# A change to a kernel

A Trainium2 kernel in Tile. Each change is traced through the code before it is run; then its result is given, and at the end why.

## The reference

~~~python
import math
import jax, jax.numpy as jnp
from jax import lax
import numpy as np
D_MODEL = 1024
BATCH = 1
SEQ = 2048
DEPTH = 1
GLA_HEADS = 4
GLA_DK = 64
GLA_DV = 128
GLA_QK_WIDTH = GLA_HEADS * GLA_DK
GLA_WIDTH = GLA_HEADS * GLA_DV
GATE_RANK = 16
GATE_NORMALIZER = 16.0
CHUNK = 64
CONV_WIDTH = D_MODEL // 2
CONV_GROUPS = 8
CONV_K = 3
MIX_WIDTH = GLA_WIDTH + CONV_WIDTH
D_FF = int(math.ceil(8 * D_MODEL / 3 / 256) * 256)
NORM_EPS = 1e-6
COL_Q = GLA_QK_WIDTH
COL_K = GLA_QK_WIDTH
COL_V = GLA_WIDTH
COL_G = GLA_WIDTH
COL_A = GATE_RANK
COL_CB = CONV_WIDTH
COL_CC = CONV_WIDTH
COL_CH = CONV_WIDTH
IN_COLS = COL_Q + COL_K + COL_V + COL_G + COL_A + COL_CB + COL_CC + COL_CH
kernel_name = "hymba_gla_shortconv_block"
def rmsnorm(x, g):
    xf = x.astype(jnp.float32)
    y = xf * lax.rsqrt(jnp.mean(xf * xf, axis=-1, keepdims=True) + NORM_EPS)
    return (y * g.astype(jnp.float32)).astype(x.dtype)
def gla_chunked(q, k, v, log_a):
    bsz, seq, heads, dk = q.shape
    dv = v.shape[-1]
    n_chunks = seq // CHUNK
    def to_chunks(t):
        return t.astype(jnp.float32).reshape(bsz, n_chunks, CHUNK, heads, t.shape[-1]).transpose(1, 0, 3, 2, 4)
    q, k, v, log_a = to_chunks(q), to_chunks(k), to_chunks(v), to_chunks(log_a)
    b = jnp.cumsum(log_a, axis=-2)
    b_last = b[..., -1:, :]
    q_i = q * jnp.exp(b)
    k_i = k * jnp.exp(-b)
    k_s = k * jnp.exp(b_last - b)
    causal = jnp.tril(jnp.ones((CHUNK, CHUNK), dtype=bool))
    scores = jnp.einsum('nbhck,nbhsk->nbhcs', q_i, k_i)
    scores = jnp.where(causal, scores, 0.0)
    o_intra = jnp.einsum('nbhcs,nbhsv->nbhcv', scores, v)
    chunk_kv = jnp.einsum('nbhsk,nbhsv->nbhkv', k_s, v)
    chunk_decay = jnp.exp(b_last[..., 0, :])
    def step(state, inp):
        dec, kv_c = inp
        return dec[..., None] * state + kv_c, state
    state0 = jnp.zeros((bsz, heads, dk, dv), jnp.float32)
    _, state_prev = lax.scan(step, state0, (chunk_decay, chunk_kv))
    o_inter = jnp.einsum('nbhck,nbhkv->nbhcv', q_i, state_prev)
    o = o_intra + o_inter
    return o.transpose(1, 0, 3, 2, 4).reshape(bsz, seq, heads, dv)
def causal_depthwise_conv(u, w):
    seq = u.shape[1]
    u_pad = jnp.pad(u, ((0, 0), (CONV_K - 1, 0), (0, 0)))
    y = w[0] * u_pad[:, 0:seq]
    for j in range(1, CONV_K):
        y = y + w[j] * u_pad[:, j:j + seq]
    return y
def setup_inputs(seed: int = 0) -> dict:
    key = jax.random.key(seed)
    ks = jax.random.split(key, 16)
    f32 = jnp.float32
    n = lambda k, shape, scale: (jax.random.normal(k, shape, f32) * scale)
    return {
        "x": n(ks[0], (BATCH, SEQ, D_MODEL), 1.0),
        "norm1_g": 1.0 + n(ks[1], (DEPTH, D_MODEL), 0.02),
        "w_in": n(ks[2], (DEPTH, D_MODEL, IN_COLS), D_MODEL ** -0.5),
        "w_gate_up": n(ks[3], (DEPTH, GATE_RANK, GLA_QK_WIDTH), GATE_RANK ** -0.5),
        "b_gate": n(ks[4], (DEPTH, GLA_QK_WIDTH), 0.01),
        "gla_norm_g": 1.0 + n(ks[5], (DEPTH, GLA_DV), 0.02),
        "conv_w": n(ks[6], (DEPTH, CONV_K, CONV_WIDTH), CONV_K ** -0.5),
        "w_out": n(ks[7], (DEPTH, MIX_WIDTH, D_MODEL), MIX_WIDTH ** -0.5),
        "norm2_g": 1.0 + n(ks[8], (DEPTH, D_MODEL), 0.02),
        "w_ffn_gate": n(ks[9], (DEPTH, D_MODEL, D_FF), D_MODEL ** -0.5),
        "w_ffn_up": n(ks[10], (DEPTH, D_MODEL, D_FF), D_MODEL ** -0.5),
        "w_ffn_down": n(ks[11], (DEPTH, D_FF, D_MODEL), D_FF ** -0.5),
        "norm_f_g": 1.0 + n(ks[12], (D_MODEL,), 0.02),
    }
def reference(x, norm1_g, w_in, w_gate_up, b_gate, gla_norm_g, conv_w, w_out,
              norm2_g, w_ffn_gate, w_ffn_up, w_ffn_down, norm_f_g):
    bsz, seq, _ = x.shape
    splits = np.cumsum([COL_Q, COL_K, COL_V, COL_G, COL_A, COL_CB, COL_CC])
    for l in range(DEPTH):
        h = rmsnorm(x, norm1_g[l])
        proj = h @ w_in[l]
        p_q, p_k, p_v, p_g, p_a, c_b, c_c, c_h = jnp.split(proj, splits, axis=-1)
        q = p_q.reshape(bsz, seq, GLA_HEADS, GLA_DK) * (GLA_DK ** -0.5)
        k = p_k.reshape(bsz, seq, GLA_HEADS, GLA_DK)
        v = p_v.reshape(bsz, seq, GLA_HEADS, GLA_DV)
        gate_logits = (p_a @ w_gate_up[l] + b_gate[l]).astype(jnp.float32)
        log_a = (jax.nn.log_sigmoid(gate_logits) / GATE_NORMALIZER).reshape(bsz, seq, GLA_HEADS, GLA_DK)
        o = gla_chunked(q, k, v, log_a)
        o = rmsnorm(o, gla_norm_g[l]).astype(x.dtype)
        o = o * jax.nn.silu(p_g.reshape(bsz, seq, GLA_HEADS, GLA_DV))
        o_gla = o.reshape(bsz, seq, GLA_WIDTH)
        u = c_c * c_h
        o_conv = c_b * causal_depthwise_conv(u, conv_w[l])
        mixed = jnp.concatenate([o_gla, o_conv], axis=-1) @ w_out[l]
        x = x + mixed
        h2 = rmsnorm(x, norm2_g[l])
        ffn = (jax.nn.silu(h2 @ w_ffn_gate[l]) * (h2 @ w_ffn_up[l])) @ w_ffn_down[l]
        x = x + ffn
    return rmsnorm(x, norm_f_g)
_drawn_inputs = setup_inputs
def setup_inputs(seed=0):
    import zlib
    import numpy as np
    out = dict(_drawn_inputs(seed))
    spreads = {}
    factors = {'b_gate': 8.0, 'gla_norm_g': 6.834, 'norm2_g': 4.98, 'norm_f_g': 2.887}
    for name, (base, spread) in spreads.items():
        noise = np.random.default_rng([zlib.crc32(name.encode()), seed]).standard_normal(out[name].shape)
        drawn = base * np.exp(spread * noise) if base else spread * noise
        out[name] = __import__('jax').numpy.asarray(drawn.astype(out[name].dtype))
    for name, factor in factors.items():
        out[name] = (out[name] * factor).astype(out[name].dtype)
    return out
~~~

## The kernel

This version passes the check below.

~~~python
from itertools import chain
import concourse.bass as bass
import concourse.tile as tile
from concourse import mybir
from concourse._compat import with_exitstack
from concourse.masks import make_identity
F32 = mybir.dt.float32
F32R = mybir.dt.float32r
U32 = mybir.dt.uint32
AF = mybir.ActivationFunctionType
ALU = mybir.AluOpType
PSUM = bass.MemoryType.PSUM
DRAM = bass.MemoryType.DRAM
P = 128
D = 1024
SEQ = 2048
PB = 512
NB = SEQ // PB
KD = D // P
PT = PB // P
HEADS = 4
DFF = 2816
NF = DFF // P
EPS = 1e-6
PRODUCTS = [
    ("A11", "B11"), ("S1", "T1"), ("A12", "B21"), ("S2", "T2"),
    ("S3", "T3"), ("A22", "T4"), ("S4", "B22"),
]
C_G1, C_G2, C_GF, C_BG, C_GN, C_CW = 0, 8, 16, 24, 26, 27
N_SMALL = 39
@with_exitstack
def tile_hymba_block(ctx, tc, x, xt, win, wa, wgu, wout, wffn, wdown, small, out):
    nc = tc.nc
    act, dve, pool, pe = nc.scalar, nc.vector, nc.gpsimd, nc.tensor
    def pool_of(name, bufs, **kw):
        return ctx.enter_context(tc.tile_pool(name=name, bufs=bufs, **kw))
    const = pool_of("const", 1)
    opp = pool_of("opp", 28)
    rawp = pool_of("rawp", 2)
    wqp = pool_of("wqp", 4)
    tp = pool_of("tp", 9)
    bx = pool_of("bx", 11)
    tiny = pool_of("tiny", 2)
    ps = pool_of("ps", 8, space=PSUM)
    dram = pool_of("dram", 1, space=DRAM)
    ident = const.tile([P, P], F32, name="ident")
    make_identity(nc, ident)
    ones = const.tile([P, P], F32, name="ones")
    dve.memset(ones[:], 1.0)
    mask = const.tile([P, 2, P], F32, name="mask")
    dve.memset(mask[:], 1.0)
    pool.affine_select(
        out=mask[:], in_=mask[:], compare_op=ALU.is_ge, fill=0.0, base=0,
        pattern=[[0, 2], [1, P]], channel_multiplier=-1,
    )
    one_t = ones[:, 0:1]
    sml = const.tile([P, N_SMALL], F32, name="sml")
    nc.sync.dma_start(sml[:], small)
    wgu_sb = const.tile([P, 256], F32, name="wgu_sb")
    wa_sb = const.tile([P, KD, 32], F32, name="wa_sb")
    scores = const.tile([P, HEADS, P], F32, name="scores")
    dve.memset(scores[:], 0.0)
    carry = const.tile([P, HEADS, P], F32, name="carry")
    dve.memset(carry[:], 0.0)
    state = [const.tile([P, P], F32, name=f"state{i}") for i in range(2)]
    halo = const.tile([P, 4, 2], F32, name="halo")
    dve.memset(halo[:], 0.0)
    def scratch(name, n):
        return [
            [dram.tile([P, PB], F32, name=f"{name}{b}_{i}") for i in range(n)] for b in range(NB)
        ]
    s_kq, s_d, s_v, s_g = scratch("sk", 4), scratch("sd", 2), scratch("sv", 4), scratch("sg", 4)
    s_mix, s_x1, s_act = scratch("sm", 4), scratch("sx", KD), scratch("sa", NF)
    s_gla = [dram.tile([P, HEADS, PB], F32, name=f"sgla{b}") for b in range(NB)]
    s_rb = [dram.tile([P, PB], F32, name=f"srb{b}") for b in range(NB)]
    def col(c):
        return sml[:, c : c + 1]
    def bank(name="mm"):
        return ps.tile([P, PB], F32, name=name, tag="mm")
    def tt(name):
        return tp.tile([P, PB], F32, name=name, tag="t")
    def bt(name, shape=(P, PB)):
        return bx.tile(list(shape), F32, name=name, tag="b")
    def load(dst, src):
        nc.sync.dma_start(dst, src)
    def store(dst, src):
        nc.scalar.dma_start(dst, src)
    def split(src, hi, lo):
        act.activation(hi, src, AF.Copy)
        dve.tensor_tensor(lo, src, hi.bitcast(F32), ALU.subtract)
    def rsqrt(y, v, l, y0):
        act.activation(l, v, AF.Ln)
        act.activation(y0, l, AF.Exp, scale=-0.5)
        dve.tensor_tensor(l, y0, y0, ALU.mult)
        dve.scalar_tensor_tensor(l, l, -0.5, v, ALU.mult, ALU.mult)
        dve.scalar_tensor_tensor(y, l, 1.5, y0, ALU.add, ALU.mult)
    def column_rstd(ssq, n):
        tot = bank("tot")
        pe.matmul(tot[:], ones[:], ssq[:], start=True, stop=True)
        finish_rstd(ssq, tot, n)
        return ssq
    def finish_rstd(v, tot, n):
        l, y0 = bt("l"), bt("y0")
        dve.tensor_scalar(v[:], tot[:], 1.0 / n, EPS, ALU.mult, ALU.add)
        rsqrt(v[:], v[:], l[:], y0[:])
    background = []
    pace = [0]
    def step():
        while background:
            try:
                next(background[0])
                return
            except StopIteration:
                background.pop(0)
    def tick():
        pace[0] += 1
        if pace[0] % 2 == 0:
            step()
    def drain_background(until=lambda: False):
        while background and not until():
            step()
    def split_op(src):
        o = opp.tile([P, 2, PB], F32R, name="op", tag="op")
        split(src, o[:, 0, :], o[:, 1, :])
        return o
    def build(quad):
        ops = {b: [] for _, b in PRODUCTS}
        def put(n, src):
            ops[n].append(split_op(src[:]))
        for k in range(4):
            b11 = quad(k, 0)
            put("B11", b11)
            b12 = quad(k, 1)
            t1 = bt("t1")
            pool.tensor_tensor(t1[:], b12[:], b11[:], ALU.subtract)
            put("T1", t1)
            b21 = quad(k + 4, 0)
            put("B21", b21)
            b22 = quad(k + 4, 1)
            pool.tensor_tensor(t1[:], b22[:], t1[:], ALU.subtract)
            put("T2", t1)
            pool.tensor_tensor(b12[:], b22[:], b12[:], ALU.subtract)
            put("T3", b12)
            pool.tensor_tensor(t1[:], t1[:], b21[:], ALU.subtract)
            put("T4", t1)
            put("B22", b22)
        return ops
    def build_first(quad, w):
        ops = {b: [] for _, b in PRODUCTS}
        h, o = {}, {}
        quarters = ("A11", "A12"), ("A21", "A22")
        for j in range(2):
            for r in range(2):
                o[r, j] = bank()
            for k in range(KD):
                h[k, j] = quad(k, j)
                x = split_op(h[k, j][:])
                name = ("B11", "B12")[j] if k < 4 else ("B21", "B22")[j]
                ops.setdefault(name, []).append(x)
                c = slice(k % 4 * P, (k % 4 + 1) * P)
                for r in range(2):
                    q = w[quarters[r][k // 4]]
                    pe.matmul(o[r, j][:], q[:, 0, c], x[:, 0, :], start=k == 0, stop=False)
                    pe.matmul(o[r, j][:], q[:, 0, c], x[:, 1, :], start=False, stop=False)
                    pe.matmul(o[r, j][:], q[:, 1, c], x[:, 0, :], start=False, stop=k == KD - 1)
        for k in range(4):
            t1 = bt("t1")
            b11, b12, b21, b22 = h[k, 0], h[k, 1], h[k + 4, 0], h[k + 4, 1]
            for n, y, a, b in (
                ("T1", t1, b12, b11), ("T2", t1, b22, t1), ("T3", b12, b22, b12), ("T4", t1, t1, b21)
            ):
                pool.tensor_tensor(y[:], a[:], b[:], ALU.subtract)
                ops[n].append(split_op(y[:]))
        return ops, [(r, j, o[r, j], True) for j in range(2) for r in range(2)]
    def weight_quarter(src):
        h = wqp.tile([P, 2, PB], F32R, name="wq", tag="wq")
        split(src, h[:, 0, :], h[:, 1, :])
        return h
    def raw_weights(src):
        raw = rawp.tile([P, 4, PB], F32, name="raw", tag="raw")
        load(raw[:], src)
        return raw
    def unit_weights(src):
        raw = raw_weights(src)
        a11, a12, a22, a21 = [raw[:, i, :] for i in range(4)]
        s1 = rawp.tile([P, PB], F32, name="s1", tag="s1", bufs=1)[:]
        w = {"A11": weight_quarter(a11)}
        pool.tensor_tensor(s1, a21, a22, ALU.add)
        w["S1"] = weight_quarter(s1)
        w["A12"] = weight_quarter(a12)
        pool.tensor_tensor(a21, a11, a21, ALU.subtract)
        pool.tensor_tensor(a11, s1, a11, ALU.subtract)
        w["S2"] = weight_quarter(a11)
        w["S3"] = weight_quarter(a21)
        w["A22"] = weight_quarter(a22)
        pool.tensor_tensor(a12, a12, a11, ALU.subtract)
        w["S4"] = weight_quarter(a12)
        return w
    def product_step(o, w, op, k, first):
        c = slice(k * P, (k + 1) * P)
        wh, wl = w[:, 0, c], w[:, 1, c]
        xh, xl = op[k][:, 0, :], op[k][:, 1, :]
        pe.matmul(o[:], wh, xh, start=first and k == 0, stop=False, skip_group_check=True)
        pe.matmul(o[:], wh, xl, start=False, stop=False, skip_group_check=True)
        pe.matmul(o[:], wl, xh, start=False, stop=k == 3, skip_group_check=True)
    def unit(src, ops, wide=()):
        w = unit_weights(src)
        o = [None] * 7
        def mul(i, bank_of=None):
            if i in wide:
                return
            o[i] = bank() if bank_of is None else o[bank_of]
            n, m = PRODUCTS[i]
            for k in range(4):
                product_step(o[i], w[n], ops[m], k, bank_of is None)
            tick()
        for i in wide:
            o[i] = bank()
        for k in range(4 if wide else 0):
            for i in wide:
                n, m = PRODUCTS[i]
                product_step(o[i], w[n], ops[m], k, True)
            step()
        mul(0)
        p1 = tt("p1")
        act.activation(p1[:], o[0][:], AF.Copy)
        mul(1)
        if wide:
            mul(2)
            c11 = tt("c11")
            dve.tensor_tensor(c11[:], o[2][:], p1[:], ALU.add)
        else:
            mul(2, 0)
            c11 = o[0]
        mul(3)
        u2 = tt("u2")
        dve.tensor_tensor(u2[:], o[3][:], p1[:], ALU.add)
        if wide:
            mul(4)
            dve.tensor_tensor(p1[:], u2[:], o[4][:], ALU.add)
        else:
            mul(4, 3)
            dve.tensor_tensor(p1[:], o[3][:], p1[:], ALU.add)
        c22 = tt("c22")
        dve.tensor_tensor(c22[:], o[1][:], p1[:], ALU.add)
        mul(5)
        dve.tensor_tensor(p1[:], p1[:], o[5][:], ALU.subtract)
        if wide:
            dve.tensor_tensor(u2[:], u2[:], o[1][:], ALU.add)
            mul(6)
        else:
            mul(6, 1)
        dve.tensor_tensor(u2[:], u2[:], o[6 if wide else 1][:], ALU.add)
        return [(0, 0, c11, not wide), (1, 1, c22, False), (1, 0, p1, False), (0, 1, u2, False)]
    def settled(c, in_psum):
        if not in_psum:
            return c
        s = tt("c11")
        act.activation(s[:], c[:], AF.Copy)
        return s
    def silu(c, in_psum):
        s = tt("sg") if in_psum else c
        act.activation(s[:], c[:], AF.Silu)
        return s
    rbs = {}
    def row_stats(b):
        ssq = tiny.tile([P, PT, 2], F32, name="ssq", tag="ssq")
        for t in range(PT):
            for e in range(2):
                xn = bt("xn")
                r0 = b * PB + t * P
                load(xn[:], x[r0 : r0 + P, e * PB : (e + 1) * PB])
                act.activation(xn[:], xn[:], AF.Square, accum_out=ssq[:, t, e : e + 1])
            yield
        v, l, y0 = [tiny.tile([P, PT], F32, name=n, tag=n) for n in ("msq", "rl", "ry")]
        dve.tensor_tensor(v[:], ssq[:, :, 0], ssq[:, :, 1], ALU.add)
        dve.tensor_scalar(v[:], v[:], 1.0 / D, EPS, ALU.mult, ALU.add)
        rsqrt(v[:], v[:], l[:], y0[:])
        rb_ps = bank("rb_ps")
        for t in range(PT):
            rep = tiny.tile([P, P], F32, name="rep", tag="rep")
            dve.tensor_copy(rep[:], v[:, t : t + 1].to_broadcast([P, P]))
            pe.transpose(rb_ps[:, t * P : (t + 1) * P], rep[:], ident[:])
        rb = bt("rb2")
        act.activation(rb[:], rb_ps[:], AF.Copy)
        store(s_rb[b][:], rb[:])
    raws = {}
    first_weights = {}
    def first_stats():
        for j in range(2):
            rb = tiny.tile([P, PB], F32, name="rb2", tag="rb")
            for k in range(KD):
                h = bt("h") if j else tt("h")
                load(h[:], xt[j, :, k, :])
                raws[j, k] = h
                if k == 0:
                    act.activation(rb[:], h[:], AF.Square)
                else:
                    q = opp.tile([P, 2, PB], F32, name="q", tag="op")
                    act.activation(q[:, 0, :], h[:], AF.Square)
                    dve.tensor_tensor(rb[:], rb[:], q[:, 0, :], ALU.add)
            if j == 0:
                raw = raw_weights(win[0])
            rbs[j] = column_rstd(rb, D)
            if j == 0:
                for n, i in (("A11", 0), ("A21", 3), ("A12", 1), ("A22", 2)):
                    first_weights[n] = weight_quarter(raw[:, i, :])
    def scaled(src, g, rb, h=None):
        if h is None:
            h = bt("h")
            load(h[:], src)
        dve.scalar_tensor_tensor(h[:], h[:], g, rb[:], ALU.mult, ALU.mult)
        return h
    def build_h(half):
        a = [bank("a_ps") for _ in range(2)]
        for j in range(2):
            b = 2 * half + j
            if b not in rbs:
                rbs[b] = tiny.tile([P, PB], F32, name="rb2", tag="rb")
                load(rbs[b][:], s_rb[b][:])
        def quad(k, j):
            h = scaled(
                xt[2 * half + j, :, k, :], col(C_G1 + k), rbs[2 * half + j],
                raws.get((2 * half + j, k)),
            )
            p0 = 32 * (k % 4)
            pe.matmul(
                a[j][p0 : p0 + 32, :], wa_sb[:, k, :], h[:], start=k < 4, stop=k >= 4,
                tile_position=(0, p0), skip_group_check=True,
            )
            return h
        first = None
        if half == 0:
            ops, first = build_first(quad, first_weights)
        else:
            ops = build(quad)
        a_sb = [bt("a_sb") for _ in range(2)]
        for j in range(2):
            act.activation(a_sb[j][:], a[j][:], AF.Copy)
            background.append(forget_gate(2 * half + j, a_sb[j]))
        return ops, first
    def forget_gate(b, a_sb):
        em, dn, el = [
            tiny.tile([P, 2, PT], F32, name=n, tag=n, bufs=4) for n in ("em", "dn", "el")
        ]
        for i in range(2):
            z = bank("z")
            pe.matmul(z[:], wgu_sb[:, i * P : (i + 1) * P], a_sb[:], start=True, stop=True)
            bg = col(C_BG + i)
            t1, t2 = bt("g1"), bt("g2")
            act.activation(t1[:], z[:], AF.Abs, bias=bg)
            dve.tensor_scalar(t2[:], z[:], bg, 0.0, ALU.add, ALU.min)
            act.activation(t1[:], t1[:], AF.Exp, scale=-1.0)
            act.activation(t1[:], t1[:], AF.Ln, bias=one_t)
            dve.tensor_tensor(t2[:], t2[:], t1[:], ALU.subtract)
            for t in range(PT):
                s = slice(t * P, (t + 1) * P)
                dve.tensor_tensor_scan(t1[:, s], ones[:], t2[:, s], 0.0, ALU.mult, ALU.add)
            bs = t1.rearrange("p (a b) -> p a b", b=P)
            dd = t2.rearrange("p (a b) -> p a b", b=P)
            act.activation(em[:, i, :], bs[:, :, 63], AF.Exp, scale=1.0 / 16.0)
            dve.tensor_tensor(dd, bs, bs[:, :, 63:64].to_broadcast([P, PT, P]), ALU.subtract)
            act.activation(el[:, i, :], dd[:, :, P - 1], AF.Exp, scale=1.0 / 16.0)
            dve.tensor_tensor(dn[:, i, :], em[:, i, :], el[:, i, :], ALU.mult)
            store(s_d[b][i][:], t2[:])
            yield
        decays[b] = em, dn, el
    def in_proj(half, ops, first):
        def units():
            for u in range(12):
                yield first if u == 0 and first else unit(win[u], ops)
        units = units()
        for dst, i0 in ((s_kq, 0), (s_kq, 2), (s_v, 0), (s_v, 2)):
            for r, j, c, p in next(units):
                store(dst[2 * half + j][i0 + r][:], settled(c, p)[:])
        for i0 in (0, 2):
            for r, j, c, p in next(units):
                store(s_g[2 * half + j][i0 + r][:], silu(c, p)[:])
        background.append(gla_half(half))
        for i0 in (0, 2):
            cc = {(r, j): settled(c, p) for r, j, c, p in next(units)}
            ch = {(r, j): c for r, j, c, _ in next(units)}
            for r in range(2):
                i = i0 + r
                for j in range(2):
                    s = tp.tile([P, PB + 2], F32, name="u", tag="t")
                    dve.tensor_tensor(s[:, 2:], ch[r, j][:], cc[r, j][:], ALU.mult)
                    dve.tensor_copy(s[:, 0:2], halo[:, i, :])
                    dve.tensor_copy(halo[:, i, :], s[:, PB : PB + 2])
                    y = cc[r, j]
                    dve.tensor_scalar(y[:], s[:, 0:PB], col(C_CW + i), None, ALU.mult)
                    for n in (1, 2):
                        dve.scalar_tensor_tensor(
                            y[:], s[:, n : n + PB], col(C_CW + 4 * n + i), y[:], ALU.mult, ALU.add
                        )
            for r, j, c, _ in next(units):
                y = cc[r, j]
                dve.tensor_tensor(y[:], c[:], y[:], ALU.mult)
                store(s_mix[2 * half + j][i0 + r][:], y[:])
    def gla_half(half):
        chunks = [(b, t) for b in (2 * half, 2 * half + 1) for t in range(PT)]
        nxt = gla_load(*chunks[0])
        for n, (b, t) in enumerate(chunks):
            cur = nxt
            s = gla_scores(b, t, *cur)
            yield
            if n + 1 < len(chunks):
                nxt = gla_load(*chunks[n + 1])
            o = gla_outputs(b, t, *s)
            yield
            gla_finish(b, t, *o)
            done.add((b, t))
            yield
    decays = {}
    done = set()
    def gla_load(b, t):
        s = slice(t * P, (t + 1) * P)
        kq, e, vt, g = [bt(n, (P, 4, P)) for n in ("kq", "ee", "vt", "gt")]
        for dst, src in ((kq, s_kq[b]), (e[:, 2:4, :], s_d[b]), (vt, s_v[b]), (g, s_g[b])):
            for i, r in enumerate(src):
                load(dst[:, i, :], r[:, s])
        act.activation(e[:, 0:2, :], e[:, 2:4, :], AF.Exp, scale=-1.0 / 16.0)
        act.activation(e[:, 2:4, :], e[:, 2:4, :], AF.Exp, scale=1.0 / 16.0)
        dve.tensor_tensor(kq[:, 0:2, :], kq[:, 0:2, :], e[:, 0:2, :], ALU.mult)
        dve.scalar_tensor_tensor(
            kq[:, 2:4, :], kq[:, 2:4, :], 0.125, e[:, 2:4, :], ALU.mult, ALU.mult
        )
        return kq, e, vt, g
    def gla_scores(b, t, kq, kt, v, g):
        sc = [ps.tile([P, 2, P], F32, name="sc", tag="mm") for _ in range(2)]
        for i in range(2):
            for e in range(2):
                r = slice(64 * e, 64 * e + 64)
                pe.matmul(sc[e][:, i, :], kq[r, i, :], kq[r, 2 + i, :], start=True, stop=True)
        smv = scores.rearrange("p (i e) c -> p e i c", e=2)
        for e in range(2):
            dve.copy_predicated(smv[:, e], mask[:].bitcast(U32), sc[e][:])
        kt_ps = ps.tile([P, 2, P], F32, name="kt_ps", tag="mm")
        for i in range(2):
            pe.transpose(kt_ps[:, i, :], kq[:, i, :], ident[:])
        v_ps = ps.tile([P, HEADS, P], F32, name="v_ps", tag="mm")
        for h in range(HEADS):
            pe.transpose(v_ps[:, h, :], v[:, h, :], ident[:])
        act.activation(kt[:, 0:2, :], kt_ps[:], AF.Copy)
        act.activation(v[:], v_ps[:], AF.Copy)
        if b or t:
            em = decays[b][0]
            for h in range(HEADS):
                i, r = h // 2, slice(64 * (h % 2), 64 * (h % 2) + 64)
                act.activation(carry[r, h, :], state[i][r, :], AF.Copy, scale=em[r, i, t : t + 1])
        return kq, kt, v, g
    def gla_outputs(b, t, kq, kt, v, g):
        first = b == 0 and t == 0
        _, dn, el = decays[b]
        o = ps.tile([P, HEADS, P], F32, name="o_ps", tag="mm")
        for h in range(HEADS):
            pe.matmul(o[:, h, :], v[:, h, :], scores[:, h, :], start=True, stop=first)
            if not first:
                pe.matmul(o[:, h, :], carry[:, h, :], kq[:, 2 + h // 2, :], start=False, stop=True)
        if b < NB - 1 or t < PT - 1:
            kv = ps.tile([P, 2, P], F32, name="kv", tag="mm")
            for i in range(2):
                for e in range(2):
                    pe.matmul(
                        kv[64 * e : 64 * e + 64, i, :], kt[:, i, 64 * e : 64 * e + 64],
                        v[:, 2 * i + e, :], start=True, stop=True,
                    )
            for i in range(2):
                last = el[:, i, t : t + 1]
                if first:
                    dve.tensor_scalar(state[i][:], kv[:, i, :], last, None, ALU.mult)
                else:
                    kvs = tiny.tile([P, P], F32, name="kvs", tag="kvs")
                    dve.tensor_scalar(kvs[:], kv[:, i, :], last, None, ALU.mult)
                    dve.scalar_tensor_tensor(
                        state[i][:], state[i][:], dn[:, i, t : t + 1], kvs[:], ALU.mult, ALU.add
                    )
        o2 = o.rearrange("p h c -> p (h c)")
        osb, sq = bt("osb"), bt("sq")
        act.activation(osb[:], o2, AF.Copy)
        act.activation(sq[:], o2, AF.Square)
        return osb, sq, g
    def gla_finish(b, t, osb, sq, g):
        rs = column_rstd(sq, P)
        dve.scalar_tensor_tensor(osb[:], osb[:], col(C_GN), rs[:], ALU.mult, ALU.mult)
        ov = osb.rearrange("p (h c) -> p h c", c=P)
        dve.tensor_tensor(ov, ov, g[:], ALU.mult)
        store(s_gla[b][:, :, t * P : (t + 1) * P], ov)
    def plain_weights(src, n):
        raw = rawp.tile([P, 4, PB], F32, name="raw", tag="raw")
        load(raw[:, 0:n, :], src)
        for i in range(n):
            h = weight_quarter(raw[:, i, :])
            for k in range(4):
                yield h[:, 0, k * P : (k + 1) * P], h[:, 1, k * P : (k + 1) * P]
    def sum_squares(ssq, y, first):
        if first:
            act.activation(ssq[:], y[:], AF.Square)
        else:
            q = tt("q")
            act.activation(q[:], y[:], AF.Square)
            pool.tensor_tensor(ssq[:], ssq[:], q[:], ALU.add)
    def build_mix(half):
        ops = []
        for k in range(KD):
            pair = []
            for j in range(2):
                b = 2 * half + j
                m = bt("m")
                load(m[:], s_gla[b][:, k, :] if k < HEADS else s_mix[b][k - HEADS][:])
                pair.append(split_op(m[:]))
            ops.append(pair)
        return ops
    def rb_later(ssq, b):
        yield
        rb = column_rstd(ssq, D)
        store(s_rb[b][:], rb[:])
        yield
    def out_proj(half, ops):
        ssq = [tiny.tile([P, PB], F32, name=f"ssx{j}", tag=f"ssx{j}", bufs=1) for j in range(2)]
        ws = chain.from_iterable(plain_weights(wout[u], 4) for u in range(4))
        for d0 in range(0, KD, 2):
            o = {(e, j): bank() for e in range(2) for j in range(2)}
            for k in range(KD):
                for e in range(2):
                    wh, wl = next(ws)
                    for j in range(2):
                        m = ops[k][j]
                        pe.matmul(o[e, j][:], wh, m[:, 0, :], start=k == 0, stop=False)
                        pe.matmul(o[e, j][:], wh, m[:, 1, :], start=False, stop=False)
                    for j in range(2):
                        pe.matmul(
                            o[e, j][:], wl, ops[k][j][:, 0, :], start=False, stop=k == KD - 1
                        )
                tick()
            for e in range(2):
                for j in range(2):
                    b, dt = 2 * half + j, d0 + e
                    y = tt("y")
                    load(y[:], xt[b, :, dt, :])
                    dve.tensor_tensor(y[:], y[:], o[e, j][:], ALU.add)
                    store(s_x1[b][dt][:], y[:])
                    sum_squares(ssq[j], y, dt == 0)
        for j in range(2):
            background.append(rb_later(ssq[j], 2 * half + j))
    def build_h2(half):
        rb = []
        for j in range(2):
            r = tiny.tile([P, PB], F32, name="rb2", tag="rb")
            load(r[:], s_rb[2 * half + j][:])
            rb.append(r)
        return build(lambda k, j: scaled(s_x1[2 * half + j][k][:], col(C_G2 + k), rb[j]))
    def ffn_up(half, ops):
        for m in range(NF // 2):
            us = unit(wffn[2 * m], ops, range(7) if m == 0 else ())
            sg = {(r, j): silu(c, p) for r, j, c, p in us}
            for r, j, c, _ in unit(wffn[2 * m + 1], ops):
                s = sg[r, j]
                dve.tensor_tensor(s[:], c[:], s[:], ALU.mult)
                store(s_act[2 * half + j][2 * m + r][:], s[:])
    def build_act(b):
        ops = []
        for f in range(NF):
            a = bt("av")
            load(a[:], s_act[b][f][:])
            ops.append(split_op(a[:]))
        return ops
    def ffn_down(b, ops):
        ssq = tiny.tile([P, PB], F32, name="ssx0", tag="ssx0", bufs=1)
        ws = chain.from_iterable(plain_weights(wdown[u], 4) for u in range(11))
        ys = []
        for d0 in range(0, KD, 4):
            o = [bank() for _ in range(4)]
            for f in range(NF):
                for e in range(4):
                    wh, wl = next(ws)
                    pe.matmul(o[e][:], wh, ops[f][:, 0, :], start=f == 0, stop=False)
                    pe.matmul(o[e][:], wh, ops[f][:, 1, :], start=False, stop=False)
                    pe.matmul(o[e][:], wl, ops[f][:, 0, :], start=False, stop=f == NF - 1)
                tick()
            for e in range(4):
                y = tt("y")
                load(y[:], s_x1[b][d0 + e][:])
                dve.tensor_tensor(y[:], y[:], o[e][:], ALU.add)
                sum_squares(ssq, y, d0 + e == 0)
                ys.append(y)
        def finish():
            yield
            rb = column_rstd(ssq, D)
            for dt in range(KD):
                y = ys[dt]
                dve.scalar_tensor_tensor(y[:], y[:], col(C_GF + dt), rb[:], ALU.mult, ALU.mult)
                store(out[b, :, dt, :], y[:])
                if dt % 2:
                    yield
        background.append(finish())
    act.preload_act_table_set("natural_log_exp_and_others")
    first_stats()
    load(wa_sb[:], wa)
    load(wgu_sb[:], wgu)
    for half in range(2):
        ops, first = build_h(half)
        if half == 0:
            background.extend([row_stats(2), row_stats(3)])
        in_proj(half, ops, first)
    for half in range(2):
        drain_background(lambda: (2 * half + 1, PT - 1) in done)
        out_proj(half, build_mix(half))
    for half in range(2):
        ffn_up(half, build_h2(half))
        for j in range(2):
            ffn_down(2 * half + j, build_act(2 * half + j))
    drain_background()
_INS = ["x", "xt", "win", "wa", "wgu", "wout", "wffn", "wdown", "small"]
_OUTS = [((NB, P, KD, PB), "float32")]
def _layout(i):
    import numpy as np
    c = np.ascontiguousarray
    x = np.asarray(i["x"])[0]
    w = np.asarray(i["w_in"])[0]
    q, k, v, g, a = 0, 256, 512, 1024, 1536
    cb, cc, ch = 1552, 2064, 2576
    def tiles(m, c0):
        return m[:, c0 : c0 + P].reshape(-1, P, P)
    def unit(m, c0, c1):
        t0, t1 = tiles(m, c0), tiles(m, c1)
        quads = [t0[:4], t0[4:], t1[4:], t1[:4]]
        return np.stack(quads).transpose(2, 0, 1, 3).reshape(P, 4, PB)
    win = [unit(w, s, s + P) for s in (k, q, v, v + 256, g, g + 256)]
    for i0 in (0, 256):
        win += [unit(w, s + i0, s + i0 + P) for s in (cc, ch, cb)]
    wa = np.zeros((P, KD, 32), w.dtype)
    wa[:, :, :16] = w[:, a : a + 16].reshape(KD, P, 16).transpose(1, 0, 2)
    wgu = np.zeros((4, 32, 256), w.dtype)
    wgu[:, :16] = np.asarray(i["w_gate_up"])[0]
    wg, wu = np.asarray(i["w_ffn_gate"])[0], np.asarray(i["w_ffn_up"])[0]
    ff = []
    for m in range(NF // 2):
        ff += [unit(s, 2 * m * P, (2 * m + 1) * P) for s in (wg, wu)]
    def stream(m, n, group):
        t = np.stack([tiles(m, d * P) for d in range(KD)])
        t = t.reshape(KD // group, group, -1, P, P).transpose(0, 2, 1, 3, 4).reshape(n, 16, P, P)
        return t.transpose(0, 2, 1, 3).reshape(n, P, 4, PB)
    small = np.concatenate(
        [
            np.asarray(i["norm1_g"])[0].reshape(8, P),
            np.asarray(i["norm2_g"])[0].reshape(8, P),
            np.asarray(i["norm_f_g"]).reshape(8, P),
            np.asarray(i["b_gate"])[0].reshape(2, P),
            np.asarray(i["gla_norm_g"])[0].reshape(1, P),
            np.asarray(i["conv_w"])[0].reshape(12, P),
        ]
    ).T
    return {
        "x": c(x),
        "xt": c(x.reshape(NB, PB, KD, P).transpose(0, 3, 2, 1)),
        "win": c(np.stack(win)),
        "wa": wa,
        "wgu": wgu.reshape(P, 256),
        "wout": c(stream(np.asarray(i["w_out"])[0], 4, 2)),
        "wffn": c(np.stack(ff)),
        "wdown": c(stream(np.asarray(i["w_ffn_down"])[0], 11, 4)),
        "small": c(small),
    }
def kernel(**inputs):
    import numpy as _np
    import concourse.bacc as _bacc
    import concourse.tile as _tile
    from concourse import mybir as _mybir
    from concourse.bass_utils import run_bass_kernel_spmd as _run
    nc = _bacc.Bacc("TRN2", target_bir_lowering=False, num_devices=1)
    given = _layout(inputs)
    arrays, args = {}, []
    for name in _INS:
        a = given[name]
        arrays[f"in_{name}_dram"] = a
        args.append(
            nc.dram_tensor(
                f"in_{name}_dram", a.shape, _mybir.dt.from_np(a.dtype), kind="ExternalInput"
            ).ap()
        )
    for i, (shape, dtype) in enumerate(_OUTS):
        dt = _mybir.dt.from_np(_np.dtype(dtype))
        args.append(nc.dram_tensor(f"out_{i}_dram", shape, dt, kind="ExternalOutput").ap())
    with _tile.TileContext(nc, schedule_with_timeline_sim=True) as tc:
        tile_hymba_block(tc, *args)
    r = _run(nc, [arrays], core_ids=[0])
    o = r.results[0]["out_0_dram"]
    return o.transpose(0, 3, 2, 1).reshape(1, SEQ, D)
~~~

## The check

Each version is built for the chip and then run in the instruction-level simulator with its race detector on. The run must end, and the outputs must be finite and agree with the reference within bounds. A version can fail by a data race, a semaphore race, a deadlock, NaN or inf, wrong values, a read of memory that it has not written, or a refusal by the build. The simulator fills memory that was never written with NaN and refuses most reads of bytes that still belong to an earlier tile. Tile gives a tile its slot at its first write; tiles of one tag take their slots in the order in which the code first writes them, while other ready work may be reordered; a deadlock over slots is found when the kernel is built. The race detector takes semaphore waits and drains, with what follows from them, as order. Queue order serves between TensorE's matmuls and transposes, except in the row-tile case below; on another engine it does not order a compute instruction's write after an earlier compute instruction's read, whatever the distance. It also counts as data races, when nothing orders them, two engines on one PSUM bank and 32-partition quadrant, reads included; two matmuls from different row tiles of one tiling mode into one bank and quadrant; and two Pool instructions in which different Q7 cores both read or both write the same 16 partitions, the cores being counted from each operand's start partition. A wait on an engine's compute instruction covers its earlier compute instructions. Most reads of SBUF or PSUM bytes last written under another tensor's name are refused, padding included.

## Change 1, to the kernel above

~~~diff
--- before.py
+++ after.py
@@ -1,3 +1,4 @@
+from contextlib import ExitStack
 from itertools import chain
 import concourse.bass as bass
 import concourse.tile as tile
@@ -82,12 +83,12 @@
     def bt(name, shape=(P, PB)):
         return bx.tile(list(shape), F32, name=name, tag="b")
     def load(dst, src):
-        nc.sync.dma_start(dst, src)
+        return nc.sync.dma_start(dst, src)
     def store(dst, src):
         nc.scalar.dma_start(dst, src)
     def split(src, hi, lo):
         act.activation(hi, src, AF.Copy)
-        dve.tensor_tensor(lo, src, hi.bitcast(F32), ALU.subtract)
+        return dve.tensor_tensor(lo, src, hi.bitcast(F32), ALU.subtract)
     def rsqrt(y, v, l, y0):
         act.activation(l, v, AF.Ln)
         act.activation(y0, l, AF.Exp, scale=-0.5)
@@ -149,12 +150,21 @@
         ops = {b: [] for _, b in PRODUCTS}
         h, o = {}, {}
         quarters = ("A11", "A12"), ("A21", "A22")
+        tot = bank("tot")
+        last = None
         for j in range(2):
             for r in range(2):
                 o[r, j] = bank()
             for k in range(KD):
-                h[k, j] = quad(k, j)
-                x = split_op(h[k, j][:])
+                with ExitStack() as stack:
+                    if last is not None:
+                        stack.enter_context(tc.issue_after(last.ins))
+                    h[k, j] = quad(k, j)
+                x = opp.tile([P, 2, PB], F32R, name="op", tag="op")
+                last = split(h[k, j][:], x[:, 0, :], x[:, 1, :])
+                if j == 0 and k < 4:
+                    second_stats(tot, 2 * k)
+                    second_stats(tot, 2 * k + 1)
                 name = ("B11", "B12")[j] if k < 4 else ("B21", "B22")[j]
                 ops.setdefault(name, []).append(x)
                 c = slice(k % 4 * P, (k % 4 + 1) * P)
@@ -284,27 +294,33 @@
         rb = bt("rb2")
         act.activation(rb[:], rb_ps[:], AF.Copy)
         store(s_rb[b][:], rb[:])
-    raws = {}
-    first_weights = {}
+    raws, first_weights, last_load = {}, {}, []
     def first_stats():
         for j in range(2):
-            rb = tiny.tile([P, PB], F32, name="rb2", tag="rb")
             for k in range(KD):
                 h = bt("h") if j else tt("h")
-                load(h[:], xt[j, :, k, :])
                 raws[j, k] = h
-                if k == 0:
-                    act.activation(rb[:], h[:], AF.Square)
-                else:
-                    q = opp.tile([P, 2, PB], F32, name="q", tag="op")
-                    act.activation(q[:, 0, :], h[:], AF.Square)
-                    dve.tensor_tensor(rb[:], rb[:], q[:, 0, :], ALU.add)
+                last_load[:] = [load(h[:], xt[j, :, k, :])]
             if j == 0:
                 raw = raw_weights(win[0])
-            rbs[j] = column_rstd(rb, D)
-            if j == 0:
-                for n, i in (("A11", 0), ("A21", 3), ("A12", 1), ("A22", 2)):
-                    first_weights[n] = weight_quarter(raw[:, i, :])
+        rb = tiny.tile([P, PB], F32, name="rb2", tag="rb")
+        for k in range(KD):
+            if k == 0:
+                act.activation(rb[:], raws[0, k][:], AF.Square)
+            else:
+                q = opp.tile([P, 2, PB], F32, name="q", tag="op")
+                act.activation(q[:, 0, :], raws[0, k][:], AF.Square)
+                dve.tensor_tensor(rb[:], rb[:], q[:, 0, :], ALU.add)
+        rbs[0] = column_rstd(rb, D)
+        for n, i in (("A11", 0), ("A21", 3), ("A12", 1), ("A22", 2)):
+            first_weights[n] = weight_quarter(raw[:, i, :])
+    def second_stats(tot, k):
+        q = opp.tile([P, 2, PB], F32, name="q", tag="op")
+        act.activation(q[:, 0, :], raws[1, k][:], AF.Square)
+        pe.matmul(tot[:], ones[:], q[:, 0, :], start=k == 0, stop=k == KD - 1)
+        if k == KD - 1:
+            rbs[1] = tiny.tile([P, PB], F32, name="rb2", tag="rb")
+            finish_rstd(rbs[1], tot, D)
     def scaled(src, g, rb, h=None):
         if h is None:
             h = bt("h")
@@ -315,7 +331,7 @@
         a = [bank("a_ps") for _ in range(2)]
         for j in range(2):
             b = 2 * half + j
-            if b not in rbs:
+            if half:
                 rbs[b] = tiny.tile([P, PB], F32, name="rb2", tag="rb")
                 load(rbs[b][:], s_rb[b][:])
         def quad(k, j):
@@ -368,7 +384,10 @@
     def in_proj(half, ops, first):
         def units():
             for u in range(12):
-                yield first if u == 0 and first else unit(win[u], ops)
+                with ExitStack() as stack:
+                    if half == 0 and u == 1:
+                        stack.enter_context(tc.issue_after(last_load[0].ins))
+                    yield first if u == 0 and first else unit(win[u], ops)
         units = units()
         for dst, i0 in ((s_kq, 0), (s_kq, 2), (s_v, 0), (s_v, 2)):
             for r, j, c, p in next(units):
~~~

### Trace

1. The diff, hunk by hunk.
 - An `ExitStack` import is added.
 - `load` now returns the SP DMA and `split` returns its DVE subtract.
 - `build_first`: a `tot` bank (tag "mm"), DVE ordering through `issue_after(last.ins)`, an inline op tile (tag "op"), and two `second_stats` calls per trip for j = 0, k < 4.
 - `first_stats`: all 16 `xt` loads come first, then statistics for block 0 only. `second_stats` squares block 1 and sums it through PE.
 - `build_h`: `if half:` replaces `if b not in rbs`.
 - `in_proj`: unit 1 of half 0 is traced behind `last_load[0].ins`.

2. Names and values. Is `rbs[1]` set before it is read?
 - `quad(k, 1)` evaluates `rbs[2 * half + j]` when it is called, first at j = 1, k = 0.
 - At j = 0 the calls are k=0: (0,1), k=1: (2,3), k=2: (4,5), k=3: (6,7). The call with 7 runs `rbs[1] = tiny.tile(...)` and `finish_rstd`.
 - So it exists five k-trips before its first reader. `rbs[0]` comes from `first_stats`.
 - In half 1, b is 2 and 3, never in `rbs` before, so `if half:` takes the same path as the old test.

3. Are block 1's squares taken from raw data?
 - `scaled` multiplies `h` in place. For `raws[1, k]` that happens at j = 1, after every `second_stats` read in the trace, so Tile records a write after a read and orders DVE behind ACT with a semaphore.
 - Likewise `raws[0, k]` is squared in `first_stats` before `scaled` rewrites it.
 - Values: `ones` is all 1.0, and matmuls k = 0..7 with `start=k == 0, stop=k == KD - 1` sum over 8 x 128 rows, giving the 1024-element sum in every partition. `finish_rstd` divides by D = 1024. This is the former quantity in another summation order.

4. Operand legality.
 - `ones` and `q[:, 0, :]` are both F32 in SBUF. The output is 512 fp32 columns, which is one bank. The first `finish_rstd` instruction reads PSUM on DVE with a single tensor input and writes SBUF.
 - The inline op tile is F32R with the same shape and tag as in `split_op`, and the arguments `split(h, x[:, 0, :], x[:, 1, :])` match `(src, hi, lo)`.
 - Only half 0 of each `q` is written, and only half 0 is read.

5. PSUM slots, 8 in tag "mm". First writes in order:
 - block 0's `tot`, a[0], the new `tot`, o[0,0], o[1,0], a[1], o[0,1], o[1,1].
 - That is exactly eight tiles, so none of them even needs a release. Later banks (`z` and the units' banks) come after both `tot` tiles have their DVE reader.

6. Does the open `tot` group disturb another? Its eight matmuls are interleaved with groups in a and o. The Trainium skill's page on PSUM states that a `first_mm` clears bits only in its own 2 KiB bank on the quadrants written. Every live tile has its own bank, so `start=True` on a or o cannot clear `tot`. The column-tiled a writes keep `tile_position=(0, p0)` and share no bank with `tot`.

7. Tag "op", 28 slots.
 - Seven `q` tiles in `first_stats` are freed by DVE adds.
 - Then x0,q0,q1,x1,q2,q3,x2,q4,q5,x3,q6,q7 and twelve more x: 24 tiles.
 - Sixteen T tiles follow. By then the eight `q` go free after their `tot` matmuls, and the four "B12" tiles after their own product matmuls, leaving 12 + 16 = 28.
 - It fits exactly. Every release needed hangs on a matmul or a DVE add traced earlier, so no cycle forms.

8. Tag "b", 11 slots.
 - Eight `raws[1, k]` now precede block 0's l and y0: 10 held. Block 1's l makes 11, and its y0 takes the slot of block 0's l, freed once block 0's `rsqrt` ends.
 - Block 0's `rsqrt` waits only on block 0's squares and its `tot`, neither needing a later "b" tile.
 - `t1` tiles then have the three slots beside those of the eight h; each is freed by its "T4" split.
 - Tag "t" holds eight `raws[0, k]` in 9 slots. Tag "rb" holds `rbs[0]` and `rbs[1]` in 2; half 1's tiles reuse them after the quads of half 0.

9. Can the DVE edge make a cycle?
 - At k = 1, j = 0 the scale in `quad` is queued behind the subtract of x0. That subtract needs ACT's copy of h[0,0], x0's slot and `rbs[0]`, all traced earlier.
 - At j = 1, k = 0 the edge points to j = 0, k = 7's subtract; at the last trip, to k = 6's. None points forward.
 - The matmul in `quad` is on PE and receives no edge. The edge is NoSync, but it replaces no data dependency: Tile still tracks h, x and rb.

10. Can the SP edge stick?
 - `last_load` finishes as the load of `xt[1, :, 7, :]`, whose "b" slot is one of the first eight, free at once.
 - The `with` in the generator stays open across `yield`, so stores and `settled` of unit 1 are also traced in it. Those are ACT-issued and get no SP edge. Any background `row_stats` loads on SP do get one, to an instruction far earlier.
 - `next(units)` for u = 2 closes the stack. No other `issue_after` is entered meanwhile, since `build_first` closed its own each trip.
 - `raw` for `win[1]` takes the second "raw" slot.

11. Removed order. The old j loop computed block 1's sum with DVE adds; those went together with their only consumer, `column_rstd(rb, D)` for j = 1. Weight splits still read `raw` after its load, and four "wq" slots hold the four first quarters. The definition of the `.ins` attribute is not printed, so nothing is concluded from it.

12. Weighing. No race, slot cycle, or wrong value was reached. The riskiest new access is `quad(k, 1)` reading `rbs[1]` and overwriting raw block 1 data. It is closed by `if k == KD - 1: rbs[1] = ...` at j = 0, k = 3, with the squares traced ahead of the in-place scale. The remaining doubt is the exact fit of tag "op" at 28. The version is forecast to pass.

Verdict before the run: it passes the check (chance of passing: 88 in 100).

### Result

The version passed the check.

## Why change 1 passed

A near version produced NaN or inf:

~~~text
NonfiniteError: srb1_300 has 65536 nan elements, 100%
~~~

From that version to this one:

~~~diff
--- before.py
+++ after.py
@@ -332,5 +332,5 @@
         for j in range(2):
             b = 2 * half + j
-            if b not in rbs:
+            if half:
                 rbs[b] = tiny.tile([P, PB], F32, name="rb2", tag="rb")
                 load(rbs[b][:], s_rb[b][:])
~~~

In half 0 `build_h` runs its `rbs` loop before any `quad` call. At that point `rbs` holds only key 0, because `first_stats` now sets only `rbs[0] = column_rstd(rb, D)`, and `rbs[1]` appears only inside `second_stats(tot, 7)`. The old test `if b not in rbs` would therefore be true for b = 1 and run `load(rbs[b][:], s_rb[b][:])` on `s_rb[1]`.

Nothing has written that scratch by then: the `row_stats` calls cover only blocks 2 and 3, and `rb_later` for block 1 is appended in `out_proj`, much later. `if half:` skips the load in half 0. In half 1 it still loads blocks 2 and 3, which `row_stats` stores.

The near version differs by that line alone. Its message names `srb1_300` with 65536 NaN elements, which is 128 x 512, one whole `[P, PB]` block. The deciding rule is the check's: memory never written holds NaN. By the code, `second_stats` would later rebind `rbs[1]`, so the loaded tile has no reader; likely the load alone raised the message.

With the guard, `rbs[1]` is made at j = 0, k = 3 and first read at j = 1, k = 0.

On a chip. No chip run of this version is shown, and a pass in the simulator leaves that open.

The trace in hindsight. The forecast was right. Step 2 decided it, by finding that `rbs[1]` is set at j = 0, k = 3, five trips before its first reader. It compared the guard with the old test only for half 1; it did not trace the old test in half 0, where it would have read unwritten `s_rb[1]`, so the fault that the new guard prevents was passed over. Recounts agree: eight banks in step 5, 12 + 16 = 28 op slots in step 7, 8 + 3 = 11 slots in step 8. The result settles step 12's doubt about that exact fit. Step 11 left `.ins` open because its definition is not printed; the pass shows that this use builds.

To carry over. When a change delays filling a cache entry, check every membership test that runs before the new fill point: its fallback may load scratch that nothing has written yet.
